# A change to a kernel

A Trainium2 kernel in raw Bass. Each change is traced through the code before it is run; then its result is given, and at the end why.

## The inputs

From the reference program:

~~~python
D_MODEL = 1024
BATCH = 1
SEQ = 256
DEPTH = 2
HEAD_DIM = 64
MIX_WIDTH = D_MODEL
MOBA_HEADS = 6
MLSTM_HEADS = 4
SWA_Q_HEADS = 6
SWA_KV_HEADS = 2
MOBA_WIDTH = MOBA_HEADS * HEAD_DIM
MLSTM_WIDTH = MLSTM_HEADS * HEAD_DIM
SWA_Q_WIDTH = SWA_Q_HEADS * HEAD_DIM
SWA_KV_WIDTH = SWA_KV_HEADS * HEAD_DIM
MOBA_BLOCK = 256
MOBA_TOPK = 3
MOBA_Q_CHUNK = 64
MLSTM_CHUNK = 64
CONV_WIDTH = 4
SWA_WINDOW = 128
ROPE_THETA = 10000.0
D_FF = 4 * D_MODEL
NORM_EPS = 1e-6
IN_SPLITS = (MOBA_WIDTH, MOBA_WIDTH, MOBA_WIDTH, SWA_Q_WIDTH, SWA_KV_WIDTH, SWA_KV_WIDTH, 2 * MLSTM_WIDTH, MLSTM_WIDTH, MLSTM_WIDTH, MLSTM_HEADS, MLSTM_HEADS)
IN_WIDTH = sum(IN_SPLITS)
GRID_W = 64
CTX_LEN = 256
N_Q_HEADS = 8
N_KV_HEADS = 2
GQA_GROUP = N_Q_HEADS // N_KV_HEADS
ATTN_WIDTH = N_Q_HEADS * HEAD_DIM
KV_WIDTH = N_KV_HEADS * HEAD_DIM
CONV_GROUPS = 4
CONV_WIDTH_2 = CONV_GROUPS * 64
CONV_K = 3
FOURIER_GROUPS = 4
FOURIER_GROUP_DIM = 64
N_BRANCHES = 3
D_FF_2 = 4 * D_MODEL
Q_BLOCK = 128
def setup_inputs(seed=0):
    out = dict(first_inputs(seed))
    for name, value in second_inputs(seed + 1).items():
        if name != "x":
            out[name + "_2"] = value
    return out
def setup_inputs(seed=0):
    import zlib
    import numpy as np
    out = dict(_drawn_inputs(seed))
    spreads = {}
    factors = {'conv_b': 4.109,
     'igate_b': 41.654,
     'mlstm_norm': 4.577,
     'moba_q_norm': 8.0,
     'moba_k_norm': 8.0,
     'swa_q_norm': 8.0,
     'swa_k_norm': 8.0,
     'swa_sinks': 3.645,
     'ctx_2': 8.0,
     'c_ctx_2': 3.045,
     'b_mod_2': 4.688,
     'g_norm1_2': 4.441,
     'g_norm2_2': 3.526,
     'g_q_2': 8.0,
     'g_k_2': 8.0}
    for name, (base, spread) in spreads.items():
        noise = np.random.default_rng([zlib.crc32(name.encode()), seed]).standard_normal(out[name].shape)
        drawn = base * np.exp(spread * noise) if base else spread * noise
        out[name] = __import__('jax').numpy.asarray(drawn.astype(out[name].dtype))
    for name, factor in factors.items():
        out[name] = (out[name] * factor).astype(out[name].dtype)
    return out
~~~

## The kernel

This version passes the check below. Parts that the changes do not touch are left out, as marked.

~~~python
from contextlib import ExitStack
from itertools import islice
import numpy as np
import concourse.bass as bass
from concourse import mybir
F32 = mybir.dt.float32
F32R = mybir.dt.float32r
ALU = mybir.AluOpType
ACT = mybir.ActivationFunctionType
AX_X = mybir.AxisListType.X
P = 128
D = 1024
KT = D // P
S = 256
# ... lines 15 to 25 left out
N_IN1 = C_GATE + 2 * ML_H
Z_LV = C_LQK
Z_LO = Z_LV + ML_H * DH
Z_GATE = Z_LO + ML_H * DH
ZW = Z_GATE + 2 * ML_H
NQK = 2 * MOBA_H + SWA_H + SWA_KV
NSL = NQK + SWA_KV
B_X3, B_F, B_Q, B_K, B_G = 0, 768, 1024, 1536, 1792
N_IN2 = B_G + 3 * D
QH, KVH = 8, 2
RAW_N, HL_N = 6, 4
CW = 2048
LOG = 264
SW = 8 * LOG
SPLIT_LEAD = 3
N1 = 11 + 4 + 32
GR1 = 10
ROWS_AFTER = 4
UC1 = 18
SRC1 = 4
GR2 = 11
MOD_K = 11
MERGE_BANK = (0, 1, 3, 4)
GATE_EVACS = (3, 3, 4, 6, 7, 8)
# ... lines 50 to 56 stand in the diff
class Slot:
    made = 0
    sets = 0
    around = 0
    def __init__(self, c, groups, step=1, around=False):
        self.around = Slot.around if around else None
        Slot.around += around
        self.c, self.here, self.step, self.n = c, groups > 0, step, 2 * groups
        self.g, self.groups = Slot.made, groups
        self.set = Slot.sets
        Slot.made += groups
        Slot.sets += self.here
        self.next = c + self.n
    def at(self, j):
        return self.c + self.step * j + (self.around is not None and j >= 2)
    def first_weights(self):
        return self.c + 2 if self.around is not None else self.next
    def uses(self):
        return 3 if self.around is not None else 1
class Layer:
    def __init__(self, l):
        c = LAYERS[-1].end if l else 0
        self.m_in = Slot(c, 2 * (l > 0), around=l > 0)
        self.c_in = self.m_in.next
        self.m_o = Slot(self.c_in + 11, 4)
        self.c_o = self.m_o.next
        self.c_mlp = self.c_o + 4
        self.end = self.c_mlp + 32
LAYERS = []
for _l in range(DEPTH):
    LAYERS.append(Layer(_l))
class Pass:
    def __init__(self, p):
        self.p, self.layer, self.stream = p, (0, 0, 1)[p], (1, 0, 0)[p]
        mini = p == 2
        self.mini = mini
        self.c = (PASSES[-1].end if p else LAYERS[-1].end) + mini
        self.m_in = Slot(self.c, 2 * mini)
        self.mod_bank = 2 if mini else 0
# ... lines 96 to 98 left out
        self.c_mlp = self.c_o + 4
        self.m_mlp = Slot(self.c_mlp + 1, not mini)
        self.end = self.c_mlp + 32 + self.m_mlp.n
        self.g = GR1 * DEPTH + GR2 * p + mini
        self.u = UC1 * DEPTH + UC2 * p
        self.t = 10 * DEPTH + 4 * p + 4 * mini
        self.src = SRC1 * DEPTH + p + mini
        self.norm = 2 * DEPTH + p + mini
        self.pow = 5 * DEPTH + 4 * p + 2 * mini
        self.mlp = DEPTH + p
        self.qk = p + mini
        self.att = 16 * p
    def ck(self, k):
        return self.c_in + k + min(max(k - MOD_K, 0), self.m_o.n)
    def step(self, t, n):
        return 16 * self.p + (4 * t + n if n < 4 else 4 + 2 * t + n if n < 6 else 6 + 2 * t + n)
    def tile(self, stage, t, b):
        return 10 * self.p + 4 * stage + 2 * t + b
    def turn_banks(self):
        return 6, 7, 1, 4 + self.u % 2
QT_BANK = (2, 3, 6, 6, 7, 5)
MT_BANK = (1, 0, 1)
TAIL_BANK = 4
C_AT = 6
PASSES = []
for _p in range(3):
    PASSES.append(Pass(_p))
assert Slot.made + sum(len(m) for m in OFF) == DEPTH * 12
class Half:
    def __init__(self, x, m, y):
        self.x, self.h = x, y % 4
# ... lines 130 to 142 stand in the diff
NTH = {c: i for i, c in enumerate(SPLITS)}
class Early:
    def __init__(self, q, mini):
        self.q, self.stream = q, 1 if mini else q.stream
        self.src, self.t, self.norm, self.pow = ((q.src - 1, q.t - 4, q.norm - 1, q.pow - 2) if mini else
                                                 (q.src, q.t, q.norm, q.pow))
EARLY = {DEPTH - 1: Early(PASSES[0], False), PASSES[0].mlp: Early(PASSES[1], False), PASSES[1].mlp: Early(PASSES[2], True)}
WITH_GATES = [k.m_in.first_weights() for k in LAYERS]
STEPS1 = 10
NORM_STEPS = [STEPS1 * l for l in range(DEPTH)]
K_ID, K_ONE, K_TRI = 0, 128, 256
K_M = 384
K_R1 = K_M + 512
K_R2 = K_R1 + 128
K_CL = K_R2 + 128
K_BD = K_CL + 2 * S
K_SEL = K_BD + 256
K_W = K_SEL + 32
def shape_constants():
    t = np.zeros((P, K_W), np.float32)
    i = np.arange(P)
    t[:, K_ID:K_ID + P] = np.eye(P)
    t[:, K_ONE:K_ONE + P] = 1.0
    t[:, K_TRI:K_TRI + P] = i[:, None] <= i[None, :]
# ... lines 167 to 196 left out
def build(nc, a, out):
    with ExitStack() as ctx:
# ... lines 199 to 211 left out
        X = sb("X", [P, NT, D])
# ... lines 213 to 258 left out
        RED = sb("RED", [P, NSUM, 16])
# ... lines 260 to 295 left out
        CTX = sb("CTX", [P, NT, D])
# ... lines 297 to 311 left out
        PS = ctx.enter_context(nc.psum_tensor("PS", [P, 8, 512], F32))
# ... lines 313 to 319 left out
        s_lo = sem("chunk_split_done")
        s_used = sem("chunk_used")
        s_gfree = sem("group_evacuated")
# ... lines 323 to 326 left out
        s_msum = sem("mod_sums_turned")
        s_modv = sem("mod_sums_copied")
# ... lines 329 to 408 left out
        s_scl = sem("norm_scales")
# ... lines 410 to 452 left out
        gates = nc.dram_tensor("gate_lines", (NG * len(PASSES), D), F32, kind="Internal").ap()
# ... lines 454 to 463 left out
        def halves(w, l, c):
            for h in range(2):
                yield tiled(w, l, 512 * h, 4, c, 512), 4, 512
        def mod_chunks(m):
            if m.here:
                for j in range(m.g, m.g + m.groups):
                    yield from halves(a["w_mod_2"], group_of(j) // 12, 512 * (group_of(j) % 12))
        def chunks1(l):
            w = a["w_in"]
            mods = mod_chunks(LAYERS[l].m_in)
# ... lines 474 to 478 left out
            yield from halves(w, l, 0)
            yield tiled(w, l, 0, KT, 512, 256), KT, 256
            for c in (768, 1280):
                yield from halves(w, l, c)
            yield tiled(w, l, 0, KT, C_LV, 256), KT, 256
            yield from mod_chunks(LAYERS[l].m_o)
            for c in (0, 512):
                yield from halves(a["w_out"], l, c)
# ... lines 487 to 489 left out
        def chunks2(q):
            w, l = a["w_in_2"], q.layer
            if q.mini:
# ... lines 493 to 499 left out
            yield from halves(w, l, B_Q)
# ... lines 501 to 510 left out
            for j in range(2):
                yield from halves(a["w_o_2"], l, 512 * j)
            chunks = mlp_chunks(a["w_ff1_2"], a["w_ff2_2"], l)
            yield next(chunks)
            yield from mod_chunks(q.m_mlp)
            yield from chunks
        LP = PASSES[-1]
# ... lines 518 to 546 left out
        def _(sp):
# ... lines 548 to 550 left out
                sp.dma_start(dst, src).then_inc(s_cst, 16)
            def small_parameters():
                const(PR0[64:72, :], a["c_2"].rearrange("l (k p) -> (l k) p", p=P))
                const(PR0[72:80, :], a["c_ctx_2"].rearrange("(k p) -> k p", p=P))
                const(PR0[80:112, :], a["conv_w"].rearrange("l j (k p) -> (l j k) p", p=P))
                const(PR0[112:120, :], a["conv_b"].rearrange("l (k p) -> (l k) p", p=P))
                const(PR1[0:96, :], a["b_mod_2"].rearrange("l (k p) -> (l k) p", p=P))
                const(PR1[96:108, :], a["w_conv_2"].rearrange("l j (k p) -> (l j k) p", p=P))
                sp.dma_start(IFB[:, :, 0:4], a["igate_b"].partition_broadcast(P)).then_inc(s_ifb, 16)
                sp.dma_start(IFB[:, :, 4:8], a["fgate_b"].partition_broadcast(P)).then_inc(s_ifb, 16)
            def load(c, src, kt, n):
                if c >= RAW_N:
                    sp.wait_ge(s_used, c - RAW_N + 1 + HL_N)
                dst = RAW[:, c % RAW_N, 0:kt * n].rearrange("p (a n) -> p a n", a=kt)
                sp.dma_start(dst, src).then_inc(s_raw[c % RAW_N], 16)
            n_row = [0]
            def rows(dst, src):
                sp.dma_start(dst, src.partition_broadcast(P)).then_inc(s_row, 16)
                n_row[0] += 1
            def parameter_rows():
                sp.dma_start(CT[:, K_M:K_W], a["constants"][:, K_M:K_W]).then_inc(s_row, 16)
                for i, name in enumerate(("moba_q_norm", "moba_k_norm", "swa_q_norm", "swa_k_norm")):
                    rows(GN[:, :, i, :], a[name])
                rows(MN[:, :, :], a["mlstm_norm"].rearrange("l h d -> l (h d)"))
# ... lines 575 to 581 stand in the diff
                if h:
                    sp.wait_ge(s_hl, 16 * h.mlp + 1)
                    if h.x >= WM_N:
                        sp.wait_ge(s_wmf, h.x - WM_N + 1)
                    sp.dma_start(WM[:, h.x % WM_N, :, :],
                                 tiled(a["w_mod_2"], h.group // 12, 256 * h.h, 2, 512 * (h.group % 12), 512)).then_inc(s_wm[h.x % WM_N], 16)
            for l in range(DEPTH):
                for k, (src, kt, n) in enumerate(chunks1(l)):
                    c = LAYERS[l].m_in.c + k
                    mod_half(c)
                    load(c, src, kt, n)
                    if c == 0:
                        small_parameters()
                    if c == ROWS_AFTER:
                        parameter_rows()
                        assert n_row[0] + 1 == N_ROWS
                    if c == LAYERS[-1].c_mlp:
                        sp.wait_ge(s_src, SRC1 * l + 3)
                        sp.wait_ge(s_mcol, LAYERS[l].m_o.set + 1)
                        sp.dma_start(CTX[:, :, :], a["ctx_2"][0].rearrange("(t p) d -> p t d", p=P)).then_inc(s_ctx, 16)
            def gate_to_dram(n, at):
                sp.wait_ge(s_gln, n + 1)
                sp.dma_start(gates[n].rearrange("(k p) -> k p", p=P), GROW[:, at, :]).then_inc(s_gd, 16)
            def gate_spread(n):
                sp.wait_ge(s_gd, 16 * n + 16)
                sp.dma_start(GTB[:, :], gates[n].partition_broadcast(P)).then_inc(s_gtb, 16)
            for q in PASSES:
                for k, (src, kt, n) in enumerate(chunks2(q)):
                    c = q.c - q.mini + k
# ... lines 611 to 619 left out
        def _(pool):
# ... lines 621 to 638 left out
            for q in PASSES:
                if q.mini:
                    rsqrt(q.pow - 2, 2)
                    rsqrt(q.pow - 1, 2)
                for j, width in enumerate((2 * KVH if q.mini else 2, 2 * (QH + KVH))):
# ... lines 644 to 647 left out
        def _(act):
# ... lines 649 to 720 left out
            def rows_out(m, bank, chunks=True):
                if m.here:
# ... lines 723 to 726 left out
                    cast(ROWS[:, :], PS[:, bank, :]).then_inc(s_mrow, 1)
# ... lines 728 to 764 left out
            for l in range(DEPTH):
                L = LAYERS[l]
                c0, g0, u0, t0, h0 = L.c_in, GR1 * l, UC1 * l, STEPS1 * l, 12 * l
# ... lines 768 to 776 left out
                else:
                    act.wait_ge(s_gfree, g0 + 1)
# ... lines 779 to 784 left out
                    act.wait_ge(s_gfree, g0 + 2)
# ... lines 786 to 797 left out
                for k in range(8):
# ... lines 799 to 813 left out
                    if k == 4:
                        copy_group(1, c0 + k, Z[:, :, 0:512], 512)
                        act.wait_ge(s_gfree, g0 + 4)
                        nc.scalar.activation(QK[:, :, 0:8, :].rearrange("p t h d -> p t (h d)"),
                                             Z[:, :, 0:512], ACT.Square).then_inc(s_sqa, 1)
                    if k == 5:
                        copy_group(0, c0 + k, Z[:, :, 512:768], 256)
                        act.wait_ge(s_gfree, g0 + 5)
                        nc.scalar.activation(QK[:, :, 8:12, :].rearrange("p t h d -> p t (h d)"),
                                             Z[:, :, 512:768], ACT.Square).then_inc(s_sq, 1)
                    if k == 6:
                        act.wait_ge(s_gfree, g0 + 3)
# ... lines 826 to 880 left out
                act.wait_ge(s_gfree, g0 + 7)
# ... lines 882 to 889 left out
                act.wait_ge(s_gfree, g0 + 8)
# ... lines 891 to 924 left out
                mlp(l, L.c_mlp, u0 + 2)
            def keys_out(qk, j, ctx, bank):
                act.wait_ge(s_qt2, j + 1)
                cast(KTB[:, :, S * ctx:S * ctx + S],
                     PS[:, bank, :].rearrange("p (a n) -> p a n", a=2)).then_inc(s_qc2, 1)
            def gate_diagonals(q):
                act.wait_ge(s_modv, 1)
# ... lines 932 to 941 left out
            def gate_line(q, n, bank, factor):
# ... lines 943 to 945 left out
                nc.scalar.activation(GROW[:, n, :], PS[0:8, bank, 0:P], ACT.Identity,
# ... lines 947 to 982 left out
            for q in PASSES:
                c0, g0, R = q.c_in, q.g, CTX if q.stream else X
# ... lines 985 to 1003 left out
                if q.mini:
# ... lines 1005 to 1016 left out
                if q.mini:
                    high(q.t, *norm_scale(q, 0, q.stream))
                if q.mini:
                    spare(q.m_in, 2)
                    spare(q.m_in, 3)
                rows_out(q.m_in, q.mod_bank, not q.mini)
                if q.mini:
# ... lines 1024 to 1026 left out
                qt0 = 3 * q.p + (1 if q.mini else 0)
                for k in range(19):
# ... lines 1029 to 1037 left out
                    if k == 0 and not q.mini:
# ... lines 1039 to 1042 left out
                    if k == 1 and q.mini:
# ... lines 1044 to 1048 left out
                    if k == 6:
                        copy_group(0, q.ck(k), ZN[:, :, N_K:1024], 256)
                        act.wait_ge(s_gfree, g0 + 3 + 2)
# ... lines 1052 to 1098 left out
                split(q.c_mlp)
                normed_high(q, 0, *norm_scale(q, 1, q.stream))
                tile_squares(q, 1, R)
                split(q.c_mlp + 1 + q.m_mlp.n)
                last_high(q, *norm_scale(q, 1, q.stream))
                gate_rows(q.p, (2, 3))
                split(q.c_mlp + 2 + q.m_mlp.n)
                mlp(q.mlp, q.c_mlp, q.u + 3, q.m_mlp)
            for half in range(2):
                cols = slice(512 * half, 512 * half + 512)
                if half:
                    act.wait_ge(s_lxa, DEPTH + len(PASSES))
# ... lines 1111 to 1118 left out
        def _(dve):
# ... lines 1120 to 1143 left out
            def low(n, scale=None, shift=None, steps=range(4)):
                first = n - steps[0] if n - steps[0] in NORM_STEPS else n
                for s in steps:
                    d, bank = 2 * s, norm_bank(first, s)
# ... lines 1148 to 1150 left out
                    full = PS[:, bank, :] if scale is None else TMP[:, s % 2, :]
                    full = full.rearrange("p (a n) -> p a n", a=2)
                    if scale is not None and shift is not None and vector_scales(s, shift):
                        for j in range(2):
                            last = ts(TMP[:, s % 2, 256 * j:256 * j + 256], PS[:, bank, 256 * j:256 * j + 256],
                                      scale(d + j), shift(d + j), ALU.mult, ALU.add)
                        link(last)
                    if scale is not None and shift is None:
                        for j in range(2):
                            last = stt(lo[:, j, :], PS[:, bank, 256 * j:256 * j + 256], scale(d + j), hi[:, j, :],
# ... lines 1161 to 1231 left out
            def mod_out(m, bank):
                if m.here:
                    dve.wait_ge(s_mcol, m.set + 1)
                    l, k = group_of(m.g) // 12, 4 * (group_of(m.g) % 12)
                    parts = PS[:, bank, :].rearrange("p (c b r) -> p c r b", c=4, b=4)
                    for j in range(m.groups):
                        last = nc.vector.tensor_reduce(MOD[:, l, k + 4 * j:k + 4 * j + 4, :],
                                                       parts[:, :, 2 * j:2 * j + 2, :], AX_X, ALU.add)
# ... lines 1240 to 1242 left out
                    tt(mod, mod, PAR[:, 128 + 48 * l + k:128 + 48 * l + k + n].unsqueeze(2).to_broadcast((P, n, 2)),
                       ALU.add).then_inc(s_modc, m.groups)
            def mod_half(q, at):
                h = HALF_AT.get((q, at))
                if not h:
                    return
                dve.wait_ge(s_wm[h.x % WM_N], 16 * (h.x // WM_N + 1))
                if h.x:
                    dve.wait_ge(s_wmf, h.x)
                for k in range(2):
                    for s in h.streams:
                        w, c = WM[:, h.x % WM_N, k, :], C32[:, 2 * h.h + k, C_AT + s:C_AT + s + 1]
                        if h.h == 0 and k == 0:
                            last = ts(ACC[:, s, :], w, c, None, ALU.mult)
                        else:
                            last = stt(ACC[:, s, :], w, c, ACC[:, s, :], ALU.mult, ALU.add)
                    if h.h == 3 or k == 0:
                        link(last)
                if h.h == 3:
                    for s in h.streams:
                        last = nc.vector.transpose(WM[:, h.x % WM_N, s, :], ACC[:, s, :])
                    link(last)
                    for s, at in zip(h.streams, h.sums()):
# ... lines 1266 to 1280 stand in the diff
                w = 1 if l and n else 2
                g = PAR[:, 32 + 16 * n + 8 * l:40 + 16 * n + 8 * l].unsqueeze(2).to_broadcast((P, KT, w))
                last = stt(SCL[:, l, n, :, 0:w], MOD[:, l, M_SC[n]:M_SC[n] + 8, 0:w], 1.0, g, ALU.add, ALU.mult)
                if n == 0:
                    last = ts(GQ2[:, l, 0, :], GQ2[:, l, 0, :], ISC, None, ALU.mult)
                last.then_inc(s_scl, 1)
                dve.wait_ge(s_scl, 2 * l + n + 1)
            def mlp(q, c, u, m, later=None):
                e = EARLY.get(q)
                for i in range(4):
                    for j in range(8):
                        if j < 4 and wide(i, j):
                            b = wide_banks(j)
                            dve.wait_ge(s_up, copies(q, i, j))
                            up = U2[:, j % 2, :].rearrange("p (a n) -> p a n", a=2)
                            tt(up, up, PS[:, b:b + 2, 256:512], ALU.add).then_inc(s_ufree, 1)
                        ahead(c + 8 * i + j + m.n)
                        if later and i == 1 and j == 0:
                            inverse_variance(*later)
                        if e and i == 2 and j == 4:
                            if e.stream:
                                norm_scales(e.q.layer, 0)
                            norm(e.norm, e.pow, CTX if e.stream else X)
                        if e and i == 3 and j == 5:
                            low(e.t, *scaled_by(e), steps=(0, 1))
                        if e and i == 3 and j > 5:
                            low(e.t + j - 4, *scaled_by(e), steps=(j - 4,))
                        if j < 4:
                            cols = 2 * (j % 2)
                            hid = HIDH[:, j // 2, cols:cols + 2, :].rearrange("p a n -> p (a n)")
                            dve.wait_ge(s_rl, 16 * q + 4 * i + j + 1)
                            if wide(i, j):
                                link(stt(U2[:, j % 2, :], U2[:, j % 2, :], 0.0, RL[:, j % 2, :], ALU.max, ALU.mult))
                            else:
                                stt(U2[:, j % 2, :], PS[:, 4 + (u + j) % 2, :], 0.0, RL[:, j % 2, :], ALU.max,
                                    ALU.mult).then_inc(s_ufree, 1)
                                dve.wait_ge(s_ufree, u + 4 * i + j + 1 + 2)
                            dve.wait_ge(s_hh, 16 * q + 4 * i + j + 1)
                            tt(HIDL[:, j // 2, cols:cols + 2, :].rearrange("p a n -> p (a n)"),
                               U2[:, j % 2, :], hid.bitcast(F32), ALU.subtract).then_inc(s_hl, 1)
                        if j > 3:
                            mod_half(q, 8 * i + j)
# ... lines 1323 to 1329 stand in the diff
                                                    ALU.mult, ALU.add, SSQ[:, 1, t:t + 1]))
                dve.wait_ge(summed, 1)
                stt(MS[:, t:t + 1], SSQ[:, 0, t:t + 1], EPS, SSQ[:, 1, t:t + 1], ALU.add, ALU.add).then_inc(mean, 1)
            for t, (rstd, normed) in enumerate(((s_rsf, s_srcf), (s_rs, s_src))):
                dve.wait_ge(rstd, 1)
                ts(YN[:, t, :], X[:, t, :], RS[:, t:t + 1], None, ALU.mult).then_inc(normed, 1)
            dve.wait_ge(s_hif, 1)
            tt(LO[:, 0, 0:4 * LOG], RAW[:, 0, 0:4 * LOG], HI[:, 0, 0:4 * LOG].bitcast(F32), ALU.subtract).then_inc(s_lof, 1)
            dve.wait_ge(s_hi, 1)
            tt(LO[:, 0, 4 * LOG:SW], RAW[:, 0, 4 * LOG:SW], HI[:, 0, 4 * LOG:SW].bitcast(F32),
               ALU.subtract).then_inc(s_lo, 1)
            low(0, lambda k: PAR[:, k:k + 1])
            for c in range(1, SPLIT_LEAD):
                split(c)
            for l in range(DEPTH):
                L = LAYERS[l]
                c0, g0, u0, t0, h0 = L.c_in, GR1 * l, UC1 * l, STEPS1 * l, 12 * l
                if l:
                    dve.wait_ge(s_rsf, l + 1)
                    ts(YN[:, 0, :], X[:, 0, :], RS[:, 0:1], None, ALU.mult).then_inc(s_srcf, 1)
                    dve.wait_ge(s_ss, 2 * l + 1)
                    stt(MS[:, 1:2], SSQ[:, 0, 1:2], EPS, SSQ[:, 1, 1:2], ALU.add, ALU.add).then_inc(s_ms, 1)
                    dve.wait_ge(s_rs, 5 * l + 1)
                    ts(YN[:, 1, :], X[:, 1, :], RS[:, 1:2], None, ALU.mult).then_inc(s_src, 1)
# ... lines 1354 to 1357 left out
                def parts(r):
# ... lines 1359 to 1365 left out
                def qk_squares(r):
                    q, z, n, _ = parts(r)
# ... lines 1368 to 1372 left out
                def qk_norm(r):
                    q, z, n, gains = parts(r)
# ... lines 1375 to 1389 left out
                def qk_sin(r):
                    q, z, n, _ = parts(r)
# ... lines 1392 to 1395 left out
                def qk_cos(r):
                    q, z, n, _ = parts(r)
# ... lines 1398 to 1410 left out
                def gates():
                    dve.wait_ge(s_gfree, g0 + 3)
# ... lines 1413 to 1597 left out
                mlp(l, L.c_mlp, u0 + 2, NO_SLOT, (2 * l + 1, 5 * l + 4))
                add_group(L.c_mlp + 30, 0, var=VAR)
                add_last(L.c_mlp + 31, l, var=VAR, norm_next=l < DEPTH - 1)
            norm_scales(0, 1)
# ... lines 1602 to 1683 left out
            for q in PASSES:
                c0, g0, R = q.c_in, q.g, CTX if q.stream else X
# ... lines 1686 to 1692 left out
                    for v in (v0, v0 + 1):
                        h, t = head_tile(v)
                        dve.wait_ge(s_x2, q.att + v + 1 + 2)
                        nc.vector.reciprocal(RN2[:, h, t:t + 1], SM2[:, h, t:t + 1]).then_inc(s_r2, 1)
                        if v >= 2:
                            turned_out(v - 2)
                def turned_out(v):
                    dve.wait_ge(s_t2, q.att + v + 1 + 2)
                    dve.wait_ge(s_o2, 8 * q.p + v // 2 + 1)
                    nc.vector.tensor_copy(PTS[:, v % 2, 0:n], PS[:, 6 + v % 2, 0:n]).then_inc(s_p2, 1)
                if q.mini:
                    ahead(q.c - 1)
                    norm(q.norm, q.pow - 1, R)
                    spare(q.m_in, 0, 1)
                    shifted_low(q.t, *norm_scale(q, 0, q.stream))
                    spare(q.m_in, 2)
                    head_squares(q, q.qk - 1, 8)
                    spare(q.m_in, 3)
                    head_norm(q, q.pow, 8, True)
                else:
                    spare(q.m_in, 0, 1, 2, 3)
                for k in range(19):
                    ahead(q.ck(k))
                    if k == MOD_K + q.m_o.n:
# ... lines 1717 to 1726 stand in the diff
                        tt(AL[:, 2:4, :], YF[:, :, :], AH[:, 2:4, :].bitcast(F32), ALU.subtract).then_inc(s_yl, 1)
                    if k == 3:
                        dve.wait_ge(s_ufree, q.u + 3 + 2)
                        link(tt(CXP[:, :, 1:1 + S], UB[:, 1, :, :], UB[:, 2, :, :], ALU.mult))
                        wc = lambda j, b: PAR[:, 224 + 6 * q.layer + 2 * j + b:225 + 6 * q.layer + 2 * j + b]
                        for b in range(2):
                            last = ts(YC[:, b, :], CXP[:, b, 0:S], wc(0, b), None, ALU.mult)
                        link(last)
                    if k in (4, 5):
                        for b in range(2):
                            last = stt(YC[:, b, :], CXP[:, b, k - 3:k - 3 + S], wc(k - 3, b), YC[:, b, :], ALU.mult,
                                       ALU.add)
                        link(last)
                        if k == 5:
                            tt(YC[:, :, :], YC[:, :, :], UB[:, 0, :, :], ALU.mult).then_inc(s_yc, 1)
                            dve.wait_ge(s_gfree, g0 + 1 + 2)
                            for e, op in enumerate((ALU.add, ALU.subtract)):
                                last = tt(SD[:, e, :], ZN[:, 0, N_F:N_Q], ZN[:, 1, N_F:N_Q], op)
                            last.then_inc(s_sd, 1)
                    if k == 7:
                        head_squares(q, q.qk, 0)
                        head_norm(q, q.pow + 1, 0, q.stream == 1)
                    if k == 8 and q.stream == 0:
                        qk = QK2[:, :, 0:10, :]
# ... lines 1751 to 1788 left out
                split(q.c_mlp)
# ... lines 1790 to 1794 left out
                split(q.c_mlp + 1 + q.m_mlp.n)
                split(q.c_mlp + 2 + q.m_mlp.n)
                mlp(q.mlp, q.c_mlp, q.u + 3, q.m_mlp)
                dve.wait_ge(s_gtc, q.p + 1)
                add_group(q.c_mlp + 30 + q.m_mlp.n, 0, R, GTB, g0 + 9)
                add_last(q.c_mlp + 31 + q.m_mlp.n, q.mlp, R, GTB, g0 + 10)
        @block.tensor
        def _(pe):
            mm = nc.tensor.matmul
            def idle_products(bank, *columns, at=K_M):
                for n in columns:
                    mm(PS[:, bank, 0:n], ONES, CT[:, at:at + n], start=True, stop=True)
# ... lines 1807 to 1824 left out
            def tile_by_tile(l, n, m, bank):
                if m.here:
                    for j in range(3):
                        mod_chunk(m, j, bank)
# ... lines 1829 to 1840 left out
                if m.here:
                    mod_chunk(m, 3, bank)
# ... lines 1843 to 1880 left out
            def tokens_out(c, bank, kt, n, ah, al, first, last, ts=None, tile=0, tiles=range(NT), half=False, apart=False, uses=1):
# ... lines 1882 to 1884 left out
                for t in tiles:
                    o = PS[:, bank + t, 0:n]
# ... lines 1887 to 1899 left out
            def feature_part(c, bank, q, ks, ts=None):
                hi, lo = slot(c, KT, 256)
                o = PS[:, bank, 256 * q:256 * q + 256]
# ... lines 1903 to 1919 left out
            def features_out(c, bank, ah, al, ts=None, tiles=None, uses=1):
                arrived(c)
                hi, lo = slot(c, KT, 256)
                for q in range(2):
                    o = PS[:, bank, 256 * q:256 * q + 256]
# ... lines 1925 to 1946 left out
            def group(g, c, n=512):
# ... lines 1948 to 1964 left out
            def mod_chunk(m, j, bank, signal=True):
                c, at = m.at(j), C_AT - 2 * (j // 2)
                pe.wait_ge(s_raw[c % RAW_N], 16 * (c // RAW_N + 1))
                for k in range(4):
                    last = mm(PS[32 * k:32 * k + 32, bank, :], C32[:, 4 * (j % 2) + k, at:at + 32],
# ... lines 1970 to 1974 left out
            def turn_rows(rows, bank):
                for k in range(4):
                    last = nc.tensor.transpose(PS[:, bank, 128 * k:128 * k + 128], rows[:, 128 * k:128 * k + 128], IDM)
                last.then_inc(s_mcol, 1)
            def mod_columns(m, bank, rows=ROWS):
                if m.here:
                    pe.wait_ge(s_mrow, m.set + 1)
                    turn_rows(rows, bank)
# ... lines 1983 to 1985 left out
            def mlp(q, c, u, m, ts, free=None, tiles=None):
# ... lines 1987 to 1989 left out
                for i in range(4):
# ... lines 1991 to 2002 left out
                    if i == 0 and q == PASSES[1].mlp:
                        pe.wait_ge(s_modv, 2)
# ... lines 2005 to 2015 left out
            for l in range(DEPTH):
                L = LAYERS[l]
                c0, g0, u0, t0, h0 = L.c_in, GR1 * l, UC1 * l, STEPS1 * l, 12 * l
                pe.wait_ge(s_ufree, u0 + 2)
                pe.wait_ge(s_gfree, g0 + 1)
                tile_by_tile(l, t0, L.m_in, 0)
                pe.wait_ge(s_gfree, g0 + 2)
# ... lines 2023 to 2126 left out
                pe.wait_ge(s_gfree, g0 + 3)
# ... lines 2128 to 2130 left out
                pe.wait_ge(s_gfree, g0 + 4)
                half_group(c0 + 6, 1, 0)
                half_group(c0 + 7, 1, 1)
                pe.wait_ge(s_gfree, g0 + 5)
# ... lines 2135 to 2146 left out
                pe.wait_ge(s_gfree, g0 + 6)
# ... lines 2148 to 2161 left out
                pe.wait_ge(s_gfree, g0 + 7)
# ... lines 2163 to 2175 left out
                pe.wait_ge(s_gfree, g0 + 8)
# ... lines 2177 to 2222 left out
                pe.wait_ge(s_modc, L.m_o.g + 4)
                half_group(L.c_o + 2, 1, 0)
                residual_turned(g0 + 9, t0 + 6, (0, 1))
                half_group(L.c_o + 3, 1, 1)
                mlp(l, L.c_mlp, u0 + 2, NO_SLOT, t0 + 6, g0 + 10)
            def turn_heads(n, steps):
                for j, (h, bank) in enumerate(steps):
                    pe.wait_ge(s_qc2, n + (2 if len(steps) == 1 else j + 1 if j < 2 else 2))
                    for k in range(2):
                        for t in range(NT):
                            last = nc.tensor.transpose(PS[:, bank, 256 * k + 128 * t:256 * k + 128 * t + 128],
                                                       QK2[:, t, h + 2 * k:h + 2 * k + 2, :].rearrange("p h d -> p (h d)"),
                                                       IDM)
                    last.then_inc(s_qt2, 1)
            def gate_rows(n, banks):
                pe.wait_ge(s_dgb, n + 1)
                for j in range(2):
                    last = mm(PS[:, banks[j], :], ONES, DGB[:, 4 * j:4 * j + 4, :].rearrange("p k n -> p (k n)"),
                              start=True, stop=True)
                last.then_inc(s_gt, 1)
            def gate_turned(q, n, bank):
                if q.layer:
                    pe.wait_ge(s_modv, 2)
                else:
# ... lines 2247 to 2253 stand in the diff
                              RED[:, a:b, :].rearrange("p s (c e) -> p e s c", e=4)[:, e, :, :], start=True, stop=True)
                last.then_inc(s_msum, 1)
            def merge_tile(q, t, n):
                b, half = divmod(n, 2)
                c, kt = q.ck((19, 19, 20, 20, 21, 22)[n]), 2 if b < 2 else 4
                arrived(c)
                hi, lo = slot(c, kt, D if b < 2 else 512)
                step = q.step(t, n)
                if step % 16 >= 4:
                    pe.wait_ge(s_mf, step - 4 + 1)
                elif step % 16 == 0:
                    pe.wait_ge(s_gfree, q.g + 9 + 2)
                elif step % 16 == 2:
                    pe.wait_ge(s_modc, q.m_o.g + q.m_o.groups)
                cols = slice(512 * half, 512 * half + 512) if b < 2 else slice(0, 512)
                for j in range(kt):
                    th, tl = (w[:, 2 * b + j, 128 * t:128 * t + 128] for w in (AH, AL))
                    o = PS[:, MERGE_BANK[step % 4], :]
                    mm(o, th, hi[:, j, cols], start=j == 0, stop=False)
                    mm(o, th, lo[:, j, cols], start=False, stop=False)
                    last = mm(o, tl, hi[:, j, cols], start=False, stop=j == kt - 1)
                last.then_inc(s_used if t and n in (1, 3, 4, 5) else s_bg, 1)
            def output_tile(q, t, half, h):
# ... lines 2277 to 2292 left out
                elif h:
# ... lines 2294 to 2302 left out
            def last_transposes(q):
                for g, bank in enumerate(q.turn_banks()):
                    if g < 2:
                        pe.wait_ge(s_tl, q.tile(1, 0, g) + 1)
                    for j in range(2):
                        last = nc.tensor.transpose(PS[:, bank, 128 * j:128 * j + 128],
                                                   YN[:, 1, 256 * g + 128 * j:256 * g + 128 * j + 128], IDM)
                    last.then_inc(s_tt, 1)
            for q in PASSES:
                c0, g0 = q.c_in, q.g
                qt0 = 3 * q.p + (1 if q.mini else 0)
# ... lines 2314 to 2320 left out
                        mm(PS[:, 4 + v % 2, 0:n], QT2[r:r + 64, h // 2, 128 * t:128 * t + 128],
                           KTB[r:r + 64, 0 if h // 4 == h % 2 else 1, 2 * S - n if q.stream else 0:2 * S],
                           start=True, stop=True).then_inc(s_s2, 1)
                def turn2(v0):
                    for v in (v0, v0 + 1):
                        pe.wait_ge(s_e2, q.att + v + 1)
                        pe.wait_ge(s_p2, q.att + v + 1)
                        for j in range(n // 128):
                            last = nc.tensor.transpose(PS[:, 6 + v % 2, 128 * j:128 * j + 128],
                                                       probs2(v, n)[:, 128 * j:128 * j + 128], IDM)
                        last.then_inc(s_t2, 1)
                def values2(v0):
                    m, t = divmod(v0 // 2, 2)
                    pe.wait_ge(s_p2, q.att + v0 + 2 + 2)
                    pe.wait_ge(s_oe2, 4 * q.p + m + 1)
                    for j in range(n // 128):
                        for e in range(2):
                            last = mm(PS[DH * e:DH * e + DH, 2, 128 * t:128 * t + 128],
                                      VB[:, j + 2 * q.stream, DH * (m // 2):DH * (m // 2) + DH],
                                      PTS[:, e, 128 * j:128 * j + 128], start=j == 0, stop=j == n // 128 - 1)
                    last.then_inc(s_o2, 1)
                if q.mini:
                    pe.wait_ge(s_gfree, g0 - 1 + 1)
                    tokens_out(q.c - 1, 0, KT, 256, AH, AL, True, True, q.t - 4)
# ... lines 2345 to 2353 stand in the diff
                                 uses=1 if k else q.m_in.uses())
                    if k == 1 and q.mini:
                        pe.wait_ge(s_qw2, q.qk)
# ... lines 2357 to 2365 stand in the diff
                    mod_done(q.m_in)
# ... lines 2367 to 2372 stand in the diff
                    for b in range(2):
                        for t in range(NT):
                            tab = CT[:, K_CL + S * f + P * t:K_CL + S * f + P * t + P]
                            last = mm(PS[:, 6 + f, 256 * b + 128 * t:256 * b + 128 * t + 128],
                                      SD[:, t, 128 * b:128 * b + 128], tab, start=True, stop=True)
                last.then_inc(s_fa, 1)
                for k in range(7, 19):
                    if k % 2:
                        pe.wait_ge(s_gfree, g0 + GATE_EVACS[(k - 7) // 2] + 2)
                    half_group(q.ck(k), 1 if k in (9, 10) else 0, (k - 7) % 2)
                    if k == MOD_K + q.m_o.n:
                        mod_columns(q.m_o, 3)
                    if k == 7:
                        pe.wait_ge(s_fac, q.p + 1)
                        for b in range(2):
                            for f in range(2):
                                last = mm(PS[:, 6, 256 * b:256 * b + 256], CT[:, K_BD + 128 * f:K_BD + 128 * f + 128],
                                          A12[:, f, b, :], start=f == 0, stop=f == 1)
                        last.then_inc(s_fy, 1)
                    if k == 10:
                        pe.wait_ge(s_qw2, q.qk + 1)
                        pe.wait_ge(s_fyc, q.p + 1)
                        pe.wait_ge(s_ufree, q.u + 3 + 2)
                        gate_turned(q, 0, 4)
                        turn_heads(qt0, ((0, 6), (4, 7), (8, 5)))
                    if k == 11:
                        pe.wait_ge(s_qc2, qt0 + 3 + 2)
                    if k >= 11:
                        v0 = pair_of(k)
                        scores2(v0)
                        if v0 >= 4:
                            values2(v0 - 4)
                    if MOD_K <= k < MOD_K + q.m_o.n:
                        j = k - MOD_K
                        if j == 0:
                            pe.wait_ge(s_gfree, g0 + 5 + 2)
# ... lines 2409 to 2420 left out
                    merge_tile(q, 1, m)
                pe.wait_ge(s_oe2, 4 * q.p + 4 + 1)
                pe.wait_ge(s_atl, q.p + 1)
                for m in (4, 5):
                    merge_tile(q, 0, m)
                merge_tile(q, 1, 4)
                pe.wait_ge(s_m2, 2 * q.p + 1)
                tile_transposes(q, 0, 0, M2)
                merge_tile(q, 1, 5)
                for h in range(2):
                    output_tile(q, 0, 0, h)
                pe.wait_ge(s_m2, 2 * q.p + 2)
                tile_transposes(q, 0, 1, M2)
                for h in range(2):
                    output_tile(q, 0, 1, h)
                for h in range(2):
                    output_tile(q, 1, 0, h)
                pe.wait_ge(s_nt, 2 * q.p + 1)
                tile_transposes(q, 1, 0, YN)
                for h in range(2):
                    output_tile(q, 1, 1, h)
                if q.m_mlp.here:
                    pe.wait_ge(s_mf, 16 * q.p + 13)
                    for j in range(2):
# ... lines 2445 to 2451 stand in the diff
                pe.wait_ge(s_nt, 2 * q.p + 2)
                last_transposes(q)
                pe.wait_ge(s_mf, 16 * q.p + 16)
                idle_products(4 + (q.u + 1) % 2, 512, 128)
                mlp(q.mlp, q.c_mlp, q.u + 3, q.m_mlp, None, tiles=q.tile(1, 1, 0))
N_CONST, N_ROWS = 10, 9
INPUTS = ["x", "ln1", "w_in", "conv_w", "conv_b", "igate_b", "fgate_b", "mlstm_norm", "moba_q_norm", "moba_k_norm",
          "swa_q_norm", "swa_k_norm", "swa_sinks", "w_out", "ln2", "w_up", "w_down", "c_2", "ctx_2", "c_ctx_2",
          "w_mod_2", "b_mod_2", "g_norm1_2", "g_norm2_2", "w_in_2", "w_conv_2", "g_q_2", "g_k_2", "w_conv_out_2",
          "w_four_out_2", "w_attn_out_2", "w_o_2", "w_ff1_2", "w_ff2_2"]
def kernel(**inputs):
    import concourse.bacc as bacc
    from concourse.bass_utils import run_bass_kernel_spmd
    nc = bacc.Bacc("TRN2", target_bir_lowering=False, num_devices=1)
    arrays, args = {}, {}
    for name in INPUTS:
        v = np.ascontiguousarray(inputs[name])
        arrays[f"in_{name}"] = v
        args[name] = nc.dram_tensor(f"in_{name}", v.shape, mybir.dt.from_np(v.dtype), kind="ExternalInput").ap()
    table = shape_constants()
    arrays["constants"] = table
    args["constants"] = nc.dram_tensor("constants", table.shape, F32, kind="ExternalInput").ap()
    out = nc.dram_tensor("out", (1, S, D), F32, kind="ExternalOutput").ap()
    build(nc, args, out)
    return run_bass_kernel_spmd(nc, [arrays], core_ids=[0]).results[0]["out"]
~~~

## The check

Each version is built for the chip and then run in the instruction-level simulator with its race detector on. The run must end, and the outputs must be finite and agree with the reference within bounds. A version can fail by a data race, a semaphore race, a deadlock, NaN or inf, wrong values, a read of memory that it has not written, or a refusal by the build. The simulator fills memory that was never written with NaN and refuses most reads of bytes that still belong to an earlier tile. The race detector takes semaphore waits and drains, with what follows from them, as order. Queue order serves between TensorE's matmuls and transposes, except in the row-tile case below; on another engine it does not order a compute instruction's write after an earlier compute instruction's read, whatever the distance. It also counts as data races, when nothing orders them, two engines on one PSUM bank and 32-partition quadrant, reads included; two matmuls from different row tiles of one tiling mode into one bank and quadrant; and two Pool instructions in which different Q7 cores both read or both write the same 16 partitions, the cores being counted from each operand's start partition. A wait on an engine's compute instruction covers its earlier compute instructions. Most reads of SBUF or PSUM bytes last written under another tensor's name are refused, padding included.

## Change 1, to the kernel above

~~~diff
--- before.py
+++ after.py
@@ -50,7 +50,8 @@
 UC2 = 19
 N_F, N_Q, N_K, N_V = 0, 256, 768, 896
 M_SH, M_SC, M_GT = (0, 24), (8, 32), (16, 40)
-OFF = ((10, (0, 1)), (11, (0, 1)), (12, (0, 1)), (13, (0, 1))), ((16, (0,)), (17, (0,)), (18, (0,))), ((19, (0,)), (20, (0,)), (21, (0,)))
+OFF = (((10, (0, 1)), (11, (0, 1)), (12, (0, 1))), ((13, (0, 1)), (16, (0,)), (17, (0,))),
+       ((18, (0,)), (19, (0,)), (20, (0,))), ((21, (0,)),))
 WM_N, WM_LEAD = 3, 3
 def group_of(n):
     return n if n < 10 else n + 4 if n < 12 else n + 10
@@ -130,13 +131,15 @@
         self.group, self.streams = OFF[m][y // 4]
         self.mlp, self.at = m, 8 * (y // 4) + 4 + y % 4
     def sums(self):
-        return [self.group + (2 * s - 10 if self.group < 12 else -8 + 8 * s if self.group < 14 else -10) for s in self.streams]
+        g = self.group
+        return [g - 10 + 2 * s if g < 12 else g - 8 + 7 * s if g < 14 else g - 10 if g < 21 else 13 for s in self.streams]
 HALVES = []
 for _m, _groups in enumerate(OFF):
     for _y in range(4 * len(_groups)):
         HALVES.append(Half(len(HALVES), _m, _y))
 HALF_AT = {(_h.mlp, _h.at): _h for _h in HALVES}
-NSUM, NSUM0 = 14, 4
+NSUM = 14
+SUMS = (0, 8, 0, 4), (1, 36, 4, 13), (2, 40, 13, 14)
 NO_SLOT = Slot(0, 0)
 MOD_AT = frozenset(m.at(j) for k in LAYERS + PASSES for m in ((k.m_in, k.m_o) if k in LAYERS else (k.m_in, k.m_o, k.m_mlp)) for j in range(m.n))
 SPLITS = [c for c in range(PASSES[-1].end) if c not in MOD_AT]
@@ -575,7 +578,7 @@
                 rows(SK[:, :, :], a["swa_sinks"])
                 for i, name in enumerate(("g_q_2", "g_k_2")):
                     rows(GQ2[:, :, i, :], a[name])
-            firsts = [L.c_mlp for L in LAYERS] + [PASSES[0].c_mlp + PASSES[0].m_mlp.n]
+            firsts = [L.c_mlp for L in LAYERS] + [q.c_mlp + q.m_mlp.n for q in PASSES]
             half_before = {firsts[h.mlp] + h.at + WM_LEAD: h for h in HALVES}
             def mod_half(c):
                 h = half_before.get(c)
@@ -1266,15 +1269,15 @@
                         last = nc.vector.tensor_reduce(RED[:, at, :], WM[:, h.x % WM_N, s, :].rearrange("p (c q) -> p c q", q=32),
                                                        AX_X, ALU.add)
                 last.then_inc(s_wmf, 1)
-            def mod_sums(l, bank, parts):
-                dve.wait_ge(s_msum, l + 1)
+            def mod_sums(i, bank, l, parts):
+                dve.wait_ge(s_msum, i + 1)
                 for at, n, k, s in parts:
                     last = tt(MOD[:, l, k:k + 4 * n, s], PS[:, bank, S + 4 * at:S + 4 * at + 4 * n],
                               PAR[:, 128 + 48 * l + k:128 + 48 * l + k + 4 * n], ALU.add)
                 last.then_inc(s_modv, 1)
             def norm_scales(l, n):
                 if l:
-                    dve.wait_ge(s_modv, 2)
+                    dve.wait_ge(s_modv, n + 2)
                     dve.wait_ge(s_modc, 12)
                 else:
                     dve.wait_ge(s_modc, 4 + 6 * n)
@@ -1323,7 +1326,7 @@
                         if i == 0 and j == 1:
                             mod_out(m, 0)
                         if i == 0 and j == 1 and q == PASSES[1].mlp:
-                            mod_sums(1, 1, ((0, 2, 0, 0), (2, 6, 16, 0), (8, 2, 0, 1)))
+                            mod_sums(1, 1, 1, ((0, 2, 0, 0), (2, 5, 16, 0), (7, 2, 0, 1)))
             for t, (summed, mean) in enumerate(((s_ssf, s_msf), (s_ss, s_ms))):
                 dve.wait_ge(s_xin[t], 16)
                 link(nc.vector.tensor_tensor_reduce(YN[:, t, 512:D], X[:, t, 512:D], X[:, t, 512:D], 1.0 / D, 0.0,
@@ -1717,10 +1720,11 @@
                         mod_out(q.m_o, 3)
                     if k == 0:
                         mod_out(q.m_in, q.mod_bank)
-                        if q.p == 0:
-                            mod_sums(0, 0, ((0, 2, 40, 0), (2, 2, 40, 1)))
-                        if q.mini:
-                            norm_scales(1, 1)
+                    if k == 4 and q.p == 0:
+                        mod_sums(0, 0, 0, ((0, 2, 40, 0), (2, 2, 40, 1)))
+                    if k == 4 and q.mini:
+                        mod_sums(2, 0, 1, ((0, 1, 36, 0),))
+                        norm_scales(1, 1)
                     if k == 18:
                         dve.wait_ge(s_yh, q.p + 1)
                         tt(AL[:, 0:2, :], YC[:, :, :], AH[:, 0:2, :].bitcast(F32), ALU.subtract)
@@ -2247,7 +2251,7 @@
                     pe.wait_ge(s_modc, 6)
                 nc.tensor.transpose(PS[0:8, bank, 0:P], MOD[:, q.layer, M_GT[n]:M_GT[n] + 8, q.stream],
                                     IDM).then_inc(s_gk, 1)
-            def mod_sums_turned(bank, halves, a, b):
+            def mod_sums_turned(bank, i, halves, a, b):
                 pe.wait_ge(s_wmf, halves)
                 for e in range(4):
                     last = mm(PS[32 * e:32 * e + 32, bank, S:S + 4 * (b - a)], CT[:, K_SEL:K_SEL + 32],
@@ -2345,9 +2349,6 @@
                 ts = q.t
                 if q.mini:
                     four_banks(q)
-                elif q.p == 0:
-                    pe.wait_ge(s_gfree, g0 + 1)
-                    mod_sums_turned(0, 8, 0, NSUM0)
                 for k in range(3):
                     pe.wait_ge(s_ufree, q.u + k + 1)
                     features_out(c0 + k if k else q.m_in.first_weights(), 4 + (q.u + k) % 2, AH, AL, None if k else ts,
@@ -2357,9 +2358,9 @@
                         turn_heads(qt0 - 1, ((8, 6),))
                     if k == 0:
                         mod_columns(q.m_in, q.mod_bank)
-                if q.p == 0:
-                    pe.wait_ge(s_modv, 1)
                 pe.wait_ge(s_gfree, g0 + 1)
+                if q.p != 1:
+                    mod_sums_turned(0, *SUMS[q.p])
                 tokens_out(c0 + 3, 0, KT, 256, AH, AL, True, True)
                 pe.wait_ge(s_gfree, g0 + 2)
                 if q.mini:
@@ -2367,6 +2368,8 @@
                 for h in range(2):
                     half_group(c0 + 4 + h, 1, h)
                 pe.wait_ge(s_gfree, g0 + 3)
+                if q.p != 1:
+                    pe.wait_ge(s_modv, q.p + 1)
                 tokens_out(c0 + 6, 0, KT, 256, AH, AL, True, True)
                 pe.wait_ge(s_sd, q.p + 1)
                 for f in range(2):
@@ -2445,7 +2448,7 @@
                         mod_chunk(q.m_mlp, j, 0, False)
                 pe.wait_ge(s_mf, 16 * q.p + 15)
                 if q.p == 1:
-                    mod_sums_turned(1, len(HALVES), NSUM0, NSUM)
+                    mod_sums_turned(1, *SUMS[1])
                 gate_rows(q.p, (2, 3))
                 if q.mini:
                     idle_products(1, 512, 512)
~~~

### Trace

1. The hunks, in order.
   - `OFF` is regrouped from 4+3+3 groups to 3+3+3+1, so a fourth MLP (index 3, `PASSES[1].mlp`) streams weight halves.
   - `Half.sums` renumbers the rows of `RED`. `NSUM` stays 14 and `SUMS` replaces `NSUM0`.
   - `firsts` gains entries for all passes (SP loads into `WM`, `s_wm`, `s_hl`, `s_wmf`).
   - `mod_sums` takes index `i` for `s_msum`, and `norm_scales` waits `s_modv` at `n + 2`.
   - In the MLP, `mod_sums(1, 1, 1, ...)` has 2+5+2 parts.
   - In the DVE pass loop, `mod_sums(0)` moves from k=0 to k=4. The mini pass gains `mod_sums(2, 0, 1, ...)`, and `norm_scales(1, 1)` moves to k=4.
   - On PE, `mod_sums_turned` takes `i`. The bank 0 call moves behind the features for p=0 and p=2, and the `s_modv` wait moves to before `tokens_out(c0 + 6)`. The bank 1 call uses `SUMS[1]`.

2. Count of groups. `assert Slot.made + sum(len(m) for m in OFF) == DEPTH * 12` had 4+3+3=10 and now has 3+3+3+1=10. There are still 40 halves, split 12, 12, 12, 4. Within an MLP, `at` reaches 8*2+4+3=23, under 32. `mod_half(q, 8 * i + j)` runs for `j > 3`, so each `at` is met once. For MLP 3, `at` is 4 to 7, at i=0.

3. Rows of `RED`.
   - Groups 10 and 11 give 0, 1 for stream 0 and 2, 3 for stream 1.
   - Group 12 gives 4 and 11, and group 13 gives 5 and 12.
   - Groups 16 to 20 give 6 to 10, and group 21 gives 13.
   
   All 14 rows are distinct and inside `NSUM`. `SUMS[0]` reads rows 0 to 3 after 8 halves (groups 10, 11). `SUMS[1]` reads rows 4 to 12 after 36 halves (through group 20). `SUMS[2]` reads row 13 after 40. Every row is written before its count.

4. Destination columns.
   - Sum 1, from row 4: `(0, 2, 0, 0)` puts groups 12, 13 in columns 0 to 7; `(2, 5, 16, 0)` puts groups 16 to 20 in 16 to 35; `(7, 2, 0, 1)` puts rows 11, 12 in columns 0 to 7 of stream 1.
   - Sum 2: `(0, 1, 36, 0)` puts group 21, layer column 9, in 36 to 39.
   
   Together they fill what the old 2+6+2 filled.

5. Can the 36 and 40 counts hang? PE asks for 36 before the MLP of `PASSES[1]`, when MLPs 0, 1 and 2 have given 36. It asks for 40 in the mini pass, after MLP 3. Both can be met. On SP, the first half of MLP 3 goes before chunk `c_mlp + m_mlp.n + 4 + 3` and waits `s_hl` at 16*3+1=49, the first low half of that MLP. That product uses an earlier chunk, already loaded. Half 39 waits `s_wmf` at 37, the half at j=4; SP is then at offset 10, with earlier offsets loaded. No cycle shows. The pass loop's call of SP `mod_half` is left out.

6. Semaphore levels. `s_msum` goes 1, 2, 3 with `mod_sums` i = 0, 1, 2, in order p=0, p=1, p=2. `s_modv` follows with 1, 2, 3. `norm_scales(1, 0)` runs in MLP 3 at i=2, j=4 and waits 2, which i=0, j=1 gave. `norm_scales(1, 1)` waits 3, given just before it; this also covers DVE's own write of `MOD` columns 36 to 39 before `SCL` reads them.

7. Does PE overwrite the sums? `mod_sums_turned(0, ...)` writes bank 0 from column S=256, at most 16 columns. `tokens_out(c0 + 3, 0, KT, 256, ...)` then writes columns 0 to 255 of banks 0 and 1. Its first product clears has_written bits over the bank. By the Trainium skill's "PSUM — Partial Sum Buffer", that clears bits and leaves data, and the sums have no later accumulation. The sums survive.

8. Is bank 0 free at the moved write? It follows `pe.wait_ge(s_gfree, g0 + 1)`, the wait in front of the tokens product into the same bank. For the mini pass, the context group used banks 0 and 1 too; `pe.wait_ge(s_qw2, q.qk)` at k=1 stands before both writes. The new write sits exactly where `tokens_out` already had to be safe.

9. DVE reads bank 0 at k=4 while PE may be writing other columns of it. Is that a bank conflict? `ahead(q.ck(4))` comes first. The start code splits chunks 0 to `SPLIT_LEAD`-1=2, so `ahead(c0 + 4)` concerns chunk c0+7. The ring of high parts has `HL_N`=4 places, so c0+7's high part takes the place of c0+3's, which must be used first. No `MOD_AT` chunk lies between them. So `tokens_out(c0 + 3)` has ended. The next PE writes, `half_group(c0 + 4 + h, 1, h)`, are of group 1; `half_group`'s body is left out, but group 0 is banks 0 and 1. `tokens_out(c0 + 6, 0, ...)` waits `s_modv` at p+1, after DVE's read.

10. ACT must read bank 0 too when it evacuates c0+3; reads against reads count. DVE waits `s_gfree` at g0+3 only at k=5. But the low split subtracts `HI`, which ACT writes. As with k=6, the copy of c0+3 would belong to ACT's k=3, and chunk c0+7's high part to ACT's next `ahead`. A wait on that split covers ACT's earlier copy. ACT's split and its k=3 lines are left out; the printed structure supports the order. ACT's following read of bank 0, at k=6, comes after PE's `s_modv` wait.

11. Does another engine need `s_modv` earlier? `gate_diagonals` waits 1 on ACT, and its call is left out. If it came before ACT's k=4 split in pass 0, DVE could not get to its sums. The printed user of its result, PE `gate_rows`, sits before the MLP, so nothing printed asks for an early call. `gate_turned` waits 2 in layer 1, already given, and reads columns 16 to 23, complete in sum 1.

12. The later `SCL`. `norm_scales(1, 1)` at k=4 is far ahead of the second norm near `c_mlp`, and `s_modc` 12 was asked for at k=0 before. The operands stay legal: DVE takes one PSUM input, and K=128 products land on partitions 32e.

13. Weighing. Rows, counts, columns and semaphore levels agree. The riskiest new access is DVE's read of bank 0 at k=4 beside PE's and ACT's use of that bank; `ahead(q.ck(k))` before it and PE's `s_modv` wait close it. The unseen call of `gate_diagonals` leaves some chance of a hang. The forecast is that the version passes.

Verdict before the run: it passes the check (chance of passing: 77 in 100).

### Result

The version passed the check. It also gave the right result on a Trainium2 chip.

## Why change 1 passed

A near version failed with a data race:

~~~text
PsumBankConflict: PSUM bank conflict (core 0): PE WRITE(PS) and the earlier DVE READ(PS) both use PSUM bank 0, partitions 0-31, and nothing orders them: the earlier instruction is DVE instruction #730 and engine PE is only synchronized with DVE instructions through #724.
Prior Instruction I-4675 : DVE TensorTensor out=[dt.float32@MOD_62_set+81:[[192, 128], [2, 8]]] in=[dt.float32@PS_set+264:[[4096, 128], [1, 8]], dt.float32@PAR_61_set+168:[[256, 128], [1, 8]]] op=AluOpType.add  update:S[mod_sums_copied]++1
[cut]
~~~

From that version to this one:

~~~diff
--- before.py
+++ after.py
@@ -2369,4 +2369,6 @@
                     half_group(c0 + 4 + h, 1, h)
                 pe.wait_ge(s_gfree, g0 + 3)
+                if q.p != 1:
+                    pe.wait_ge(s_modv, q.p + 1)
                 tokens_out(c0 + 6, 0, KT, 256, AH, AL, True, True)
                 pe.wait_ge(s_sd, q.p + 1)
@@ -2378,6 +2380,4 @@
                                       SD[:, t, 128 * b:128 * b + 128], tab, start=True, stop=True)
                 last.then_inc(s_fa, 1)
-                if q.p != 1:
-                    pe.wait_ge(s_modv, q.p + 1)
                 for k in range(7, 19):
                     if k % 2:
~~~

The change reads the turned sums out of bank 0 later: DVE's `mod_sums` for pass 0 moves from k=0 to k=4, and pass 2 gains one there, while PE keeps using bank 0 for the pass's own groups. The weakest place is PE's next product into that bank, `tokens_out(c0 + 6, 0, KT, 256, AH, AL, True, True)`. The `s_gfree` wait at `g0 + 3` printed in front of it did not cover DVE's read of the sums.

The line that covers it is `pe.wait_ge(s_modv, q.p + 1)`, because the last add of `mod_sums` carries `.then_inc(s_modv, 1)`.

In the near version that wait stood after the `s_fa` products, so behind `tokens_out(c0 + 6, ...)`. The message names a PE write and the earlier DVE read, instruction #730, on bank 0, partitions 0-31, with PE synchronized only through DVE #724. The DVE instruction reads 8 columns, two groups of 4, from offset 264, that is, from S + 8, and updates `mod_sums_copied`: the second part of `((0, 2, 40, 0), (2, 2, 40, 1))`. The PE instruction is not named; likely it is the first product of `tokens_out(c0 + 6, ...)`.

The rule is the checker's, printed in the check and the message: two engines on one bank and quadrant need an order, whatever the columns. The PSUM page of the Trainium skill states the same hazard for the chip.

The trace in hindsight. The forecast was right. Step 9 decided it: it named `tokens_out(c0 + 6, 0, ...)` and the `s_modv` wait that puts its write into bank 0 after DVE's read. The counts in steps 2 to 6 recompute: 10 groups, 40 halves, 14 rows, 8, 36 and 40 halves, `s_modv` 1 to 3. Step 9 rested on the unprinted bodies of `ahead` and `half_group`, step 10 on ACT's left-out split, and step 11 on the left-out call of `gate_diagonals`; step 5 left SP's pass-loop call open. The pass settles in the simulator that these orders hold and nothing hangs.

To carry over. When a PSUM read on one engine is moved later among another engine's products, check that the wait on that read stands before the next write into the same bank and quadrant, even where the columns are disjoint.
